# A change to a kernel

A Trainium2 kernel in raw Bass. Each change is traced through the code before it is run; then its result is given, and at the end why.

## The inputs

From the reference program:

~~~python
D_MODEL = 1024
BATCH = 1
SEQ = 256
DEPTH = 1
CHUNK = 64
Q_BLOCK = 128
A_HEADS = 8
A_HEAD_DIM = 64
A_WIDTH = A_HEADS * A_HEAD_DIM
IDX_HEADS = 8
IDX_DIM = 64
IDX_TOPK_MAX = 256
B_HEADS = 4
B_QK_DIM = 64
B_V_DIM = 128
B_QK_WIDTH = B_HEADS * B_QK_DIM
B_WIDTH = B_HEADS * B_V_DIM
MIX_WIDTH = A_WIDTH + B_WIDTH
IN_WIDTH = 3 * A_WIDTH + IDX_HEADS * IDX_DIM + IDX_DIM + IDX_HEADS + 2 * B_QK_WIDTH + 2 * B_WIDTH
REL_BUCKETS = 32
REL_MAX_DIST = 128
N_EXPERTS = 32
TOP_K = 4
D_FF = 1024
SWIGLU_LIMIT = 7.0
SWIGLU_ALPHA = 1.702
ROPE_BASE = 10000.0
RMS_EPS = 1e-5
LN_EPS = 1e-6
kernel_name = "hybrid_dsa_retention_moe_block"
_drawn_inputs = setup_inputs
def setup_inputs(seed: int = 0) -> dict:
    key = jax.random.key(seed)
    ks = jax.random.split(key, 16)
    f32 = jnp.float32
    def nrm(k, shape, scale):
        return jax.random.normal(k, shape, f32) * scale
    return {
        "x": nrm(ks[0], (BATCH, SEQ, D_MODEL), 1.0),
        "norm1_gain": 1.0 + nrm(ks[1], (DEPTH, D_MODEL), 0.02),
        "w_in": nrm(ks[2], (DEPTH, D_MODEL, IN_WIDTH), D_MODEL ** -0.5),
        "rel_bias": nrm(ks[3], (REL_BUCKETS, A_HEADS), 0.5),
        "idx_k_ln_gain": 1.0 + nrm(ks[4], (DEPTH, IDX_DIM), 0.02),
        "idx_k_ln_bias": nrm(ks[5], (DEPTH, IDX_DIM), 0.02),
        "ret_gn_gain": 1.0 + nrm(ks[6], (DEPTH, B_WIDTH), 0.02),
        "w_out": nrm(ks[7], (DEPTH, MIX_WIDTH, D_MODEL), MIX_WIDTH ** -0.5),
        "norm2_gain": 1.0 + nrm(ks[8], (DEPTH, D_MODEL), 0.02),
        "w_router": nrm(ks[9], (DEPTH, D_MODEL, N_EXPERTS), D_MODEL ** -0.5),
        "b_router": nrm(ks[10], (DEPTH, N_EXPERTS), 0.01),
        "w_mlp1": nrm(ks[11], (DEPTH, N_EXPERTS, D_MODEL, 2 * D_FF), D_MODEL ** -0.5),
        "b_mlp1": nrm(ks[12], (DEPTH, N_EXPERTS, 2 * D_FF), 0.01),
        "w_mlp2": nrm(ks[13], (DEPTH, N_EXPERTS, D_FF, D_MODEL), D_FF ** -0.5),
        "b_mlp2": nrm(ks[14], (DEPTH, N_EXPERTS, D_MODEL), 0.01),
        "final_gain": 1.0 + nrm(ks[15], (D_MODEL,), 0.02),
    }
def setup_inputs(seed=0):
    import zlib
    import numpy as np
    out = dict(_drawn_inputs(seed))
    spreads = {}
    factors = {'b_mlp1': 8.0, 'b_mlp2': 8.0, 'final_gain': 2.863}
    for name, (base, spread) in spreads.items():
        noise = np.random.default_rng([zlib.crc32(name.encode()), seed]).standard_normal(out[name].shape)
        drawn = base * np.exp(spread * noise) if base else spread * noise
        out[name] = jnp.asarray(drawn.astype(out[name].dtype))
    for name, factor in factors.items():
        out[name] = (out[name] * factor).astype(out[name].dtype)
    return out
~~~

## The kernel

This version passes the check below. Parts that the changes do not touch are left out, as marked.

~~~python
import numpy as np
import concourse.bass as bass
from concourse import mybir
from contextlib import ExitStack
F32 = mybir.dt.float32
BF16 = mybir.dt.bfloat16
I32 = mybir.dt.int32
ALU = mybir.AluOpType
ACT = mybir.ActivationFunctionType
AX = mybir.AxisListType
P = 128
D = 1024
S = 256
TT = S // P
KD = D // P
CH = 64
AH, DH = 8, 64
BH, BV = 4, 128
TOPK_KEYS = 64
NE, TOPK, FF = 32, 4, 1024
SLOTS = 64
HALVES = 14
# ... lines 23 to 31 left out
REL = 384
# ... lines 33 to 36 left out
def constants():
    ident = np.eye(P, dtype=np.float32)
    inv = (1.0 / (np.float32(10000.0) ** np.linspace(0.0, 1.0, 32, dtype=np.float32))).astype(np.float32)
    ang = np.arange(S, dtype=np.float32)[:, None] * inv[None, :]
    rot = np.stack([np.cos(ang), np.sin(ang)], 1).astype(np.float32)
    rot = rot.reshape(TT, P, 2, 32).transpose(1, 2, 0, 3).reshape(P, 128)
    log_g = np.log(1.0 - 2.0 ** (-5.0 - np.arange(BH, dtype=np.float64)))
    m = np.arange(P)[:, None, None]
    n = np.concatenate([np.arange(S), np.arange(P)])[None, None, :]
# ... lines 46 to 59 stand in the diff
    ctx = ExitStack()
    with ctx:
        def sb(name, shape, dt=F32):
            return ctx.enter_context(nc.sbuf_tensor(name, shape, dt))
        def sem(name):
            return ctx.enter_context(nc.semaphore(name))
        w1r = sb("w1r", [P, 16, 2048])
        w2r = sb("w2r", [P, 4, 2048])
        acc = sb("acc", [P, TT, D])
        hx = sb("hx", [P, 2048])
        arena = sb("arena", [P, 5888])
        bias3 = sb("bias3", [96, 2048], BF16)
# ... lines 72 to 74 left out
        ident, slotn, pick = small[:, 0:128], small[:, 128:192], small[:, 192:224]
# ... lines 76 to 78 left out
        cols = sb("cols", [P, 30])
        G1, GN, G2, LNG, LNB, GQ = 0, 8, 12, 20, 21, 22
        st = sb("st", [P, 112])
# ... lines 82 to 84 left out
        def carve(region, at, shape):
            n = int(np.prod(shape))
            v = region[:, at:at + n]
            if len(shape) == 2:
                v = v.rearrange("p (a b) -> p a b", a=shape[0])
            if len(shape) == 3:
                v = v.rearrange("p (a b c) -> p a b c", a=shape[0], b=shape[1])
            return v
# ... lines 93 to 95 left out
        win = [w1r[:, 2 * i:2 * i + 2, :].rearrange("p a (k n) -> p (a k) n", k=4) for i in range(4)]
        hT = carve(hx, 0, [KD, S])
        xcos, xsin = carve(w2flat, 0, [TT, 512]), carve(w2flat, 1024, [TT, 512])
        qiT = carve(w2flat, 2048, [4, S])
# ... lines 100 to 118 left out
        relT, onehot, relb = carve(arena, 576, [REL]), carve(arena, 1088, [REL]), carve(arena, 1600, [AH])
        L = carve(arena, 2048, [AH, KW])
        bsrc = carve(arena, 2048, [2048])
        gain_rows, ln_rows = carve(arena, 1620, [P]), carve(arena, 1748, [P])
        kiT = carve(arena, 5120, [S])
        zeros = carve(arena, 5120, [S])
        kiw = carve(arena, 5376, [TT, 72])
        kin = carve(arena, 5520, [TT, P])
        x2T = carve(arena, 3840, [KD, S])
        w1_extra = carve(arena, 3840, [2048])
        x2n = carve(arena, 2304, [512])
        wr = carve(arena, 2816, [KD, NE])
        lg, lw = carve(arena, 3072, [TT, 40]), carve(arena, 3152, [TT, 40])
# ... lines 132 to 138 stand in the diff
        gated = carve(arena, 256, [TT, 2, 128])
        hg = carve(arena, 768, [512])
        hgT = carve(arena, 1280, [2, 4, P])
        glu, lin, sig = (carve(arena, 2304 + 512 * i, [512]) for i in range(3))
        ysb = carve(arena, 3840, [2, 512])
        gT = carve(arena, 4864, [2, S])
        actT = carve(arena, 5376, [4, P])
        gT_last = carve(arena, 768, [2, S])
        actT_30 = b2f[:, :].rearrange("p (c n) -> p c n", c=4)
# ... lines 148 to 150 left out
        res = w1r[:, 9:10, :].rearrange("p a (t d) -> p (a t) d", t=TT)
        ps = ctx.enter_context(nc.psum_tensor("ps", [P, 8, 512], F32))
        x_in = [sem(f"x_in{t}") for t in range(TT)]; cols_sb = sem("cols_sb"); small_in = sem("small_in"); rel_in = sem("rel_in"); gain_in = sem("gain_in"); ln_in = sem("ln_in"); rot_in = sem("rot_in")
        wki_in = sem("wki_in"); dec_in = sem("dec_in"); br_in = sem("br_in"); gq_in = sem("gq_in"); rank_in = sem("rank_in"); wr_in = sem("wr_in"); late_consts = sem("late_consts")
        win_in = [sem(f"win_in{i}") for i in range(4)]
        wout_in = sem("wout_in"); w2_whole = sem("w2_whole")
        relT_out = sem("relT_out"); relb_in = sem("relb_in")
        bias_in = sem("bias_in"); b2_in = sem("b2_in"); gates_ready = sem("gates_ready"); bias_part = sem("bias_part"); bias_left = sem("bias_left"); pool_chain = sem("pool_chain")
        squared = sem("squared"); ms_ready = sem("ms_ready"); root_ready = sem("root_ready")
# ... lines 160 to 165 stand in the diff
        kiw_sb = sem("kiw_sb"); kin_ready = sem("kin_ready"); kiT_tr = sem("kiT_tr"); kiT_sb = sem("kiT_sb")
        qi_dve = sem("qi_dve"); qi_act = sem("qi_act")
# ... lines 168 to 176 left out
        exp_done = sem("exp_done"); p_norm = sem("p_norm"); p_tr = sem("p_tr"); pT_act = sem("pT_act"); pT_dve = sem("pT_dve")
        pv_done = sem("pv_done"); mixA_sb = sem("mixA_sb")
# ... lines 179 to 185 stand in the diff
        w1_half = [sem(f"w1_half{i}") for i in range(4)]
        w1_early = sem("w1_early")
        w2_last = [sem(f"w2_last{i}") for i in range(6)]
        w1_used = sem("w1_used"); w2_used = sem("w2_used")
        p_ready = sem("p_ready"); gated_ready = sem("gated_ready"); gathered = sem("gathered")
        hg_sb = sem("hg_sb"); hg_tr = sem("hg_tr"); hgT_sb = sem("hgT_sb"); hgT_part = sem("hgT_part")
        z_read = sem("z_read"); glu_ready = sem("glu_ready");
        prod_ready = sem("prod_ready"); sig_ready = sem("sig_ready"); act_ready = sem("act_ready")
        act_tr = sem("act_tr"); actT_sb = sem("actT_sb"); y_sb = sem("y_sb")
        gT_tr = sem("gT_tr"); gT_sb = sem("gT_sb"); total = [sem(f"total{t}") for t in range(TT)]
        shifted = sem("shifted")
        y_dve = sem("y_dve"); opened = sem("opened"); based = sem("based"); fin_sq = sem("fin_sq"); fin_inv = sem("fin_inv"); fin_root = sem("fin_root"); res_ready = sem("res_ready")
        last_dma = sem("last_dma")
        def z_bank(base, e):
            return 2 if isinstance(base, int) and isinstance(e, int) and e == 1 else 4
        block = ctx.enter_context(nc.Block())
        x_v = x[0].rearrange("(t p) d -> p t d", p=P)
        win_v = w_in[0].rearrange("(k p) n -> p k n", p=P)
        w1_v = w_mlp1[0].rearrange("e (c p i a) f -> e c i p (a f)", c=2, p=P, i=2)
# ... lines 205 to 207 left out
        C_QI, C_QKB, C_VB, C_GB, C_QA, C_KA, C_VA = range(7)
        CHUNK_COL = (1536, 2120, 2632, 3144, 0, 512, 1024)
        @block.sync
        def _(sp):
            def load_win(c):
                if c >= 4:
                    sp.wait_ge(proj_done, c - 2)
                sp.dma_start(win[c % 4], win_v[:, :, CHUNK_COL[c]:CHUNK_COL[c] + 512]).then_inc(win_in[c % 4], 16)
            def load_w1(e, i, pair):
                sp.dma_start(w1r[:, 2 * pair:2 * pair + 2, :].rearrange("p a f -> p (a f)"), w1_v[e, i // 2, i % 2]).then_inc(w1_in[pair], 16)
            def load_w2(e, c):
                sp.dma_start(w2r[:, 2 * c:2 * c + 2, :].rearrange("p a f -> p (a f)"), w2_v[e, c]).then_inc(w2_in[c], 16)
# ... lines 220 to 226 stand in the diff
            sp.dma_start(dec, c_dec.rearrange("p (h n) -> p h n", h=BH)).then_inc(dec_in, 16)
            load_win(3)
            for c in range(4, 7):
                load_win(c)
            for i in range(4):
                sp.dma_start(b2f[32 * i:32 * i + 32, :], b_mlp2[0][:, 512 * (i % 2):512 * (i % 2) + 512]).then_inc(b2_in, 16)
            sp.wait_ge(proj_done, 5)
            load_w1(2, 3, 3)
            sp.wait_ge(proj_done, 6)
# ... lines 236 to 241 left out
            sp.wait_ge(proj_done, 7)
# ... lines 243 to 248 left out
            sp.wait_ge(proj_done, 8)
            load_w1(0, 2, 2)
            sp.dma_start(hx[:, :], w1_v[0, 1, 1, :, 0:2048]).then_inc(w1_in[3], 16)
# ... lines 252 to 258 stand in the diff
            load_w1(1, 3, 7)
            sp.wait_ge(out_mm, 4)
            load_w1(1, 0, 4)
            sp.wait_ge(route_mm, 2)
            sp.dma_start(w1_extra, w1_v[0, 1, 1, :, 2048:4096]).then_inc(w1_in[3], 16)
            def next_half(base, e, par, h):
                sp.wait_ge(w1_used, 8 * base + (8 * (e - 2) + 4 * h + 4))
                at = 8 * par + 4 * h
                sp.dma_start(w1r[:, at:at + 4, :].rearrange("p a f -> p (a f)"), w1_c[e, h]).then_inc(w1_half[2 * par + h], 16)
            def next_w1(base, e, par, pairs=range(4)):
                for i in pairs:
                    sp.wait_ge(w1_used, 8 * base + (8 * (e - 2) + 2 * i + 2))
                    load_w1(e, i, 4 * par + i)
# ... lines 272 to 278 left out
            def last_w2(base):
                for e, at in ((NE - 2, 0), (NE - 1, 4)):
                    sp.wait_ge(w1_used, 8 * base + 8 * (NE - 2) + at + 2)
                    sp.dma_start(w1r[:, at:at + 2, :].rearrange("p a f -> p (a f)"), w2_v[e, 0]).then_inc(w2_last[at // 2], 16)
                    sp.wait_ge(w1_used, 8 * base + 8 * (NE - 2) + at + 4)
                    if at == 0:
                        sp.dma_start(w1r[:, 2:4, :].rearrange("p a f -> p (a f)"), w2_v[e, 1]).then_inc(w2_last[1], 16)
                    else:
                        sp.dma_start(w1r[:, 6, :], w2_v[e, 1, :, 0:2048]).then_inc(w2_last[3], 16)
                        sp.dma_start(w1r[:, 7, 0:1024], w2_v[e, 1, :, 2048:3072]).then_inc(w2_last[4], 16)
                        sp.dma_start(w1r[:, 7, 1024:2048], w2_v[e, 1, :, 3072:4096]).then_inc(w2_last[5], 16)
            def rest_of_sweep(base):
# ... lines 291 to 298 left out
                def by_row(e, par, rows):
                    for k in rows:
                        pair = 4 * par + k // 2
# ... lines 302 to 311 stand in the diff
                next_w2(base, 4)
                with sp.Fori(3, 6) as m:
# ... lines 314 to 325 left out
            sp.wait_ge(sweeps_ready, 1)
            n = sp.value_load(n_sweeps[0:1, 0:1], min_val=1, max_val=SWEEPS)
            with sp.If(n > 1):
                with sp.Fori(1, n) as r:
# ... lines 330 to 333 left out
                    next_w1(base, 1, 1)
                    rest_of_sweep(base)
            sp.wait_ge(w1_used, n * (8 * NE))
            sp.dma_start(fgb, final_gain.rearrange("(a d) -> a d", a=1).to_broadcast((P, D))).then_inc(last_dma, 16)
            out_v = out[0].rearrange("(t p) d -> p t d", p=P)
# ... lines 339 to 346 stand in the diff
            chain = [0]
            def link(ins):
                chain[0] += 1
                ins.then_inc(pool_chain, 1)
                pool.wait_ge(pool_chain, chain[0])
            for half in (slice(0, 64), slice(64, 128)):
                pool.dma_start(ln_rows[0:1, half], idx_k_ln_gain).then_inc(ln_in, 16)
                pool.dma_start(ln_rows[1:2, half], idx_k_ln_bias).then_inc(ln_in, 16)
            pool.dma_start(onehot[0:32, :], c_onehot).then_inc(rel_in, 16)
            pool.dma_start(relb[0:32, :], rel_bias).then_inc(rel_in, 16)
            pool.dma_start(rot, c_rot.rearrange("p (a t n) -> p a t n", a=2, t=TT)).then_inc(rot_in, 16)
            pool.wait_ge(win_in[C_QKB], 16)
# ... lines 359 to 384 left out
        def _(act):
# ... lines 386 to 398 left out
            nc.scalar.activation(st[:, 4:6], st[:, 0:2], ACT.Sqrt, scale=1.0 / D, bias=spare[:, 2:3]).then_inc(root_ready, 1)
            act.wait_ge(norm1_ready, 1)
# ... lines 401 to 412 stand in the diff
            for j in range(4):
# ... lines 414 to 418 left out
            act.wait_ge(proj_done, 3)
            for t in range(TT):
                nc.scalar.activation(qkb[:, t, :], ps[:, t, :], ACT.Copy, scale=st[:, 6 + t:7 + t]).then_inc(qkb_sb, 1)
            act.wait_ge(bias_in, 16)
            nc.scalar.activation(bias3[0:32, :], bsrc[0:32, :], ACT.Copy).then_inc(bias_part, 1)
            act.wait_ge(proj_done, 4)
            for t in range(TT):
                nc.scalar.activation(vb[:, t, :], ps[:, 2 + t, :], ACT.Copy, scale=st[:, 6 + t:7 + t]).then_inc(vb_sb, 1)
            act.wait_ge(qkbT_tr, 1)
            nc.scalar.activation(qbT, ps[:, 4, :].rearrange("p (h n) -> p h n", h=2), ACT.Copy).then_inc(qkbT_sb, 1)
            act.wait_ge(qkbT_tr, 2)
            nc.scalar.activation(kbT, ps[:, 5, :].rearrange("p (h n) -> p h n", h=2), ACT.Copy).then_inc(qkbT_sb, 1)
            act.wait_ge(row_mm, 1)
            nc.scalar.activation(rstd_row, ps[:, 6, 0:S], ACT.Copy).then_inc(row_sb, 1)
            act.wait_ge(bias_left, 1)
            nc.scalar.activation(bias3[32:64, :], bsrc[32:64, :], ACT.Copy).then_inc(bias_part, 1)
# ... lines 435 to 504 left out
            def take_act(base, e, to=actT):
                act.wait_ge(act_tr, base + e + 1)
                nc.scalar.activation(to, ps[:, 7, :].rearrange("p (c n) -> p c n", c=4), ACT.Copy).then_inc(actT_sb, 1)
            def take_y(base, e, par):
# ... lines 509 to 512 left out
                nc.scalar.activation(ysb[hi:hi + 64, 1, :], ps[hi:hi + 64, 6, :], ACT.Copy).then_inc(y_sb, 1)
            def take_y_half(base, e, par, bank):
                act.wait_ge(w2_used, 4 * base + 4 * (e + 1))
                lo = 64 * par
                nc.scalar.activation(ysb[lo:lo + 64, 0, :], ps[lo:lo + 64, bank, :], ACT.Copy).then_inc(y_sb, 1)
            def take_gateT():
                act.wait_ge(first_made, 3)
                nc.scalar.activation(gateT[:, :], ps[:, 0, 0:P], ACT.Copy).then_inc(first_copied, 1)
            def take_gT(half_base, m, to=gT):
                act.wait_ge(gT_tr, half_base + m + 1)
                nc.scalar.activation(to, ps[:, 7, :].rearrange("p (a n) -> p a n", a=2), ACT.Copy).then_inc(gT_sb, 1)
            def step(base, hb, m, par, first=False, last=False):
                e = 2 * m + par
                if not (first and par == 0):
                    sigmoid(base, e - 1)
# ... lines 528 to 533 stand in the diff
                    take_y(base, e - 1, 1 - par)
            def final(base, hb):
                sigmoid(base, NE - 2)
                take_act(base, NE - 2, actT_30)
# ... lines 538 to 541 left out
                nc.scalar.activation(spare[:, 0:1], spare[:, 1:2], ACT.Sqrt)
                take_y_half(base, NE - 2, 0, 4)
                take_y_half(base, NE - 1, 1, 5)
            def sweep(base, hb, start=False):
# ... lines 546 to 553 stand in the diff
                    step(base, hb, m, 1)
                step(base, hb, NE // 2 - 1, 0, last=True)
                final(base, hb)
            sweep(0, 0, start=True)
            act.wait_ge(sweeps_ready, 1)
# ... lines 559 to 562 left out
            def root(t):
                act.wait_ge(fin_sq, t + 1)
                nc.scalar.activation(st[:, 4 + t:5 + t], st[:, t:t + 1], ACT.Sqrt, scale=1.0 / D, bias=spare[:, 2:3]).then_inc(fin_root, 1)
            act.wait_ge(total[0], n)
            nc.scalar.activation(arena[:, 2304:3328], ps[:, 0:2, :].rearrange("p b n -> p (b n)"), ACT.Square,
                                 accum_out=st[:, 0:1]).then_inc(fin_sq, 1)
            root(0)
            act.wait_ge(total[1], n)
            act.wait_ge(fin_inv, 1)
            nc.scalar.activation(arena[:, 2304:3328], ps[:, 2:4, :].rearrange("p b n -> p (b n)"), ACT.Square,
                                 accum_out=st[:, 1:2]).then_inc(fin_sq, 1)
# ... lines 574 to 579 stand in the diff
            chain = [0]
            def link(ins):
                chain[0] += 1
                ins.then_inc(dve_chain, 1)
                dve.wait_ge(dve_chain, chain[0])
            v.memset(spare[:, 1:2], 1.0).then_inc(one_ready, 1)
            v.memset(zeros, 0.0).then_inc(zeros_ready, 1)
# ... lines 587 to 589 left out
            v.tensor_copy(cols[:, 0:20], ps[:, 2, 384:404]).then_inc(cols_sb, 1)
            dve.wait_ge(cols_sb, 1)
            for g in range(4):
                t, k = g // 2, 4 * (g % 2)
                dve.wait_ge(xt_done, g + 1)
                v.tensor_tensor(hT[:, k:k + 4, P * t:P * t + P], ps[:, 4 + g, :].rearrange("p (k n) -> p k n", k=4),
                                cols[:, k:k + 4].rearrange("p (k a) -> p k a", a=1).to_broadcast((P, 4, P)),
                                ALU.mult).then_inc(hT_ready, 1)
            dve.wait_ge(root_ready, 1)
# ... lines 599 to 611 left out
            v.tensor_scalar(st[:, 26:28], mv[:, :, 1], LN_EPS, None, ALU.add).then_inc(ms_ready, 1)
            dve.wait_ge(root_ready, 2)
            link(v.reciprocal(st[:, 30:32], st[:, 28:30]))
            for t in range(TT):
                v.tensor_scalar(kin[:, t, :].rearrange("p (a n) -> p a n", a=2),
                                kiw[:, t, 0:64].rearrange("p (a n) -> p a n", a=1).to_broadcast((P, 2, 64)),
                                mv[:, t, 0:1], st[:, 30 + t:31 + t], ALU.subtract, ALU.mult).then_inc(kin_ready, 1)
# ... lines 619 to 629 stand in the diff
                for t, (a, b) in enumerate(((0, P), (P, KW))):
                    w = kiw[:, t, 64 + h:65 + h]
                    if h == 0:
                        ins = v.tensor_scalar(score[:, a:b], hot[:, a:b], w, None, ALU.mult)
# ... lines 634 to 720 left out
            for g in range(4):
# ... lines 722 to 724 left out
                v.tensor_copy(mixT[:, g, :], ps[:, 6 + g % 2, 0:S]).then_inc(mixA_sb, 1)
            def residual(t, c):
                dve.wait_ge(out_mm, 2 * t + c + 1)
                sl = acc[:, t, 512 * c:512 * c + 512]
                v.tensor_tensor(sl, ps[:, 2 * t + c, :], sl, ALU.add).then_inc(x2_ready, 1)
            def half2(t):
                dve.wait_ge(squared, 3 + 2 * t)
                v.tensor_scalar(st[:, 104 + t:105 + t], st[:, 100 + 2 * t:101 + 2 * t], 1.0 / D, RMS_EPS, ALU.mult, ALU.add).then_inc(first_half, 1)
            def norm2(t):
                dve.wait_ge(root_ready, 4 + t)
# ... lines 735 to 738 left out
            def choose(t):
# ... lines 740 to 742 left out
                link(v.max(top8[:, t, :], lg[:, t, 0:NE]))
                link(v.tensor_copy(largest[:, t, 0:TOPK], top8[:, t, 0:TOPK]))
                link(v.match_replace(lw[:, t, :], largest[:, t, :], lg[:, t, :], TAKEN))
                v.tensor_scalar(chosen[:, t, :], lw[:, t, 0:NE], -3.2e38, None, ALU.is_lt).then_inc(chosen_ready, 1)
# ... lines 747 to 752 stand in the diff
            dve.wait_ge(wr_in, 16)
            v.tensor_tensor(wr, wr, cols[:, G2:G2 + KD].rearrange("p (k a) -> p k a", a=1).to_broadcast((P, KD, NE)),
                            ALU.mult).then_inc(wr_ready, 1)
            dve.wait_ge(proj_done, 8)
# ... lines 757 to 773 left out
            def gates():
                for t in range(TT):
                    dve.wait_ge(ex_done, t + 1)
                    link(v.reciprocal(st[:, 20 + t:21 + t], st[:, 10 + t:11 + t]))
# ... lines 778 to 785 stand in the diff
                v.tensor_scalar(n_sweeps[0:1, 0:1], st[0:1, 80:81], 1.0, None, ALU.add).then_inc(sweeps_ready, 1)
            def one_hot(base, e, par, free=True):
                if free:
                    dve.wait_ge(hg_tr, base + e - 1)
                    dve.wait_ge(w1_used, 8 * base + 8 * (e - 1))
# ... lines 791 to 796 left out
            def take_hgT(base, e, par):
                dve.wait_ge(hg_tr, base + e + 1)
                v.tensor_tensor(hgT[:, par].rearrange("p j (c n) -> p (j c) n", c=2), ps[:, 7, :].rearrange("p (b n) -> p b n", b=8),
                                cols[:, GQ:GQ + 8].rearrange("p (b a) -> p b a", a=1).to_broadcast((P, 8, SLOTS)),
                                ALU.mult).then_inc(hgT_sb, 1)
# ... lines 802 to 883 left out
            with dve.If(n > 1):
                with dve.Fori(1, n) as r:
                    v.tensor_scalar(rank[:, :, :], rank[:, :, :], -float(SLOTS), None, ALU.add).then_inc(shifted, 1)
                    dve.wait_ge(shifted, r)
                    dve.wait_ge(total[1], r)
                    sweep(dve.snap(r * NE), dve.snap(r * (NE // 2)))
            def inverse(t):
                dve.wait_ge(fin_root, t + 1)
                v.reciprocal(st[:, 6 + t:7 + t], st[:, 4 + t:5 + t]).then_inc(fin_inv, 1)
                dve.wait_ge(fin_inv, t + 2)
            def result(t, c):
                v.scalar_tensor_tensor(res[:, t, 512 * c:512 * c + 512], ps[:, 2 * t + c, :], st[:, 6 + t:7 + t],
                                       fgb[:, 512 * c:512 * c + 512], ALU.mult, ALU.mult).then_inc(res_ready, 1)
            dve.wait_ge(last_dma, 16)
            dve.wait_ge(total[1], n)
            v.tensor_tensor(res[:, 1, 512:1024], ps[:, 3, :], fgb[:, 512:1024], ALU.mult).then_inc(fin_inv, 1)
# ... lines 900 to 905 left out
        def _(pe):
            mm = nc.tensor.matmul
# ... lines 908 to 913 stand in the diff
                for g in range(2):
                    for k in range(4):
# ... lines 916 to 921 stand in the diff
                for k in range(KD):
                    ins = mm(ps[:, bank + t, 0:n], hT[:, k, P * t:P * t + P], w[:, k, 0:n], start=(k == 0), stop=(k == KD - 1))
                return ins
            def by_token(w, bank, n):
# ... lines 926 to 928 left out
            def by_head(w, bank):
# ... lines 930 to 934 left out
            def chunk(c, banks, form):
                pe.wait_ge(win_in[c % 4], 16 * (c // 4 + 1))
                ins = form(win[c % 4], banks) if form is by_head else form(win[c % 4], banks, 512)
                ins.then_inc(proj_done, 1)
            pe.wait_ge(wki_in, 16)
            for t in range(TT):
# ... lines 941 to 955 stand in the diff
                b = 4 + 2 * (j % 2)
                if j == 0:
                    pe.wait_ge(kiT_sb, 1)
                    pe.wait_ge(relT_sb, 1)
                    pe.wait_ge(qi_dve, 1)
                    pe.wait_ge(qi_act, 1)
# ... lines 962 to 969 left out
            pe.wait_ge(win_in[C_QKB], 16)
# ... lines 971 to 975 left out
            ins.then_inc(proj_done, 1)
# ... lines 977 to 1036 left out
            ins.then_inc(proj_done, 1)
# ... lines 1038 to 1045 left out
            def values(g):
# ... lines 1047 to 1050 left out
                for i, rows in enumerate(halves):
                    h = 2 * g + i
                    mm(ps[rows, 6 + g % 2, 0:S], va[:, 0, DH * h:DH * h + DH], pT[:, h % 4, 0:S], start=True, stop=False)
                for i, rows in enumerate(halves):
                    h = 2 * g + i
                    ins = mm(ps[rows, 6 + g % 2, P:S], va[:, 1, DH * h:DH * h + DH], pT[:, h % 4, S:KW], start=False, stop=True)
# ... lines 1057 to 1062 stand in the diff
                        pe.wait_ge((pT_act, pT_dve)[h % 2], h // 2)
                    for j in range(3):
                        ins = nc.tensor.transpose(ps[:, 4 + h % 2, P * j:P * j + P], L[:, h, P * j:P * j + P], ident)
                    ins.then_inc(p_tr, 1)
# ... lines 1067 to 1072 stand in the diff
                    ins = mm(ps[:, 2 * t + c, :], mixT[:, k, P * t:P * t + P], wout[:, k, 512 * c:512 * c + 512], start=False, stop=(k == 3))
                if k == 3:
# ... lines 1075 to 1097 left out
            def z_bias(base, e, par, free=True):
                if free:
                    pe.wait_ge(z_read, base + e)
                for n in range(2):
                    for c in range(2):
                        cols_z = bias3[:, 1024 * n:1024 * n + 1024].rearrange("p (q s) -> p q s", s=16)[:, :, 8 * c:8 * c + 8]
                        mm(ps[64 * c:64 * c + 64, z_bank(base, e) + n, :], sel_z[:, par, :], cols_z, start=True, stop=False)
# ... lines 1105 to 1111 left out
            route(0)
            project(1, 1, range(2, 4))
# ... lines 1114 to 1137 stand in the diff
                    for c in range(2):
                        ins = mm(ps[64 * c:64 * c + 64, 7, :], onehotP[:, par, t, :], acc[:, t, 512 * c:512 * c + 512],
# ... lines 1140 to 1146 left out
            def z_rows(base, e, lap, k, par, halves, early=None, row=None):
                if halves and k % 4 == 0:
                    pe.wait_ge(w1_half[2 * par + k // 4], 16 * lap)
                if not halves and k % 2 == 0:
                    pe.wait_ge(w1_in[4 * par + k // 2], 16 * lap + ((32 if row is not None else 16) if par == 0 and k == 6 else 0))
                if early is not None:
                    pe.wait_ge(w1_early, 16 * early)
                for n in range(2):
                    for c in range(2):
                        cols_z = (w1r[:, 8 * par + k, :] if row is None else row)[:, 1024 * n:1024 * n + 1024].rearrange("p (q s) -> p q s", s=16)[:, :, 8 * c:8 * c + 8]
                        ins = mm(ps[64 * c:64 * c + 64, z_bank(base, e) + n, :], hgT[:, par, k % 4, 64 * (k // 4):64 * (k // 4) + 64],
                                 cols_z, start=False, stop=(k == 7))
                ins.then_inc(w1_used, 1)
# ... lines 1160 to 1183 left out
            def down_late(par, row, act, ks, landed, hb, bank):
                for k in ks:
                    if k in landed:
                        pe.wait_ge(w2_last[landed[k]], hb + 16)
                    for c in range(2):
                        at = 64 * (par ^ c)
                        col = 1024 * (k % 2) + 512 * c
                        ins = mm(ps[at:at + 64, bank, :], act[:, k % 4, 64 * (k // 4):64 * (k // 4) + 64],
                                 w1r[:, row + k // 2, col:col + 512], start=(k == 0), stop=(k == 7))
                    if k % 2 == 1:
                        ins.then_inc(w2_used, 1)
            def gate_T():
                pe.wait_ge(gates_ready, TT)
                for i in range(4):
                    ins = mm(ps[32 * i:32 * i + 32, 0, 0:P], gate[:, i // 2, :], ident, start=True, stop=True)
                ins.then_inc(first_made, 1)
# ... lines 1200 to 1211 left out
            def open_sum(t):
                for c in range(2):
                    ins = mm(ps[:, 2 * t + c, :], bias3[:, 0:P], bias3[:, 0:512], start=True, stop=False)
                ins.then_inc(opened, 1)
            def add_expert(t, par, gates, stop=False):
                for c in range(2):
                    at = 64 * (par ^ c)
                    ins = mm(ps[:, 2 * t + c, :], gates[at:at + 64, c, P * t:P * t + P], ysb[at:at + 64, c, :], start=False, stop=stop)
                return ins
# ... lines 1221 to 1227 left out
            def step(base, hb, wb, rb, m, par, first=False, last=False, whole=False):
                e = 2 * m + par
                halves = not (isinstance(m, int) and m < 2)
                if halves:
                    lap = rb * (HALVES - par) + m - 1
                else:
                    lap = rb * (2 + par) + m + 1
                head = first and par == 0
# ... lines 1236 to 1244 stand in the diff
                if not head:
                    gather(base, e + 1, 1 - par)
                if head and isinstance(base, int):
# ... lines 1248 to 1258 left out
                z_rows(base, e, lap, 4, par, halves)
                if par == 1 and not first:
                    scatter(base, hb, m - 1, 1)
                z_rows(base, e, lap, 5, par, halves)
# ... lines 1263 to 1273 stand in the diff
                    pe.wait_ge(y_sb, base + e - 1)
                    pe.wait_ge(gT_sb, hb + m)
                    for t in range(TT):
                        add_expert(t, 0, gT)
                if not head and not last:
                    down(base, wb, e - 1, 1 - par, free=not (first and par == 1), whole=rb * 14 + (e - WHOLE[0]) if whole else None)
            def final(base, hb, wb, rb):
                e, lap = NE - 1, rb * 3 + 3
# ... lines 1282 to 1286 left out
                for k in range(5, 7):
                    z_rows(base, e, lap, k, 1, False)
                gates_T(base, hb, NE // 2 - 1)
                z_rows(base, e, lap, 7, 1, False)
# ... lines 1291 to 1309 stand in the diff
                    add_expert(t, 1, gT_last, stop=True).then_inc(total[t], 1)
            def sweep(base, hb, wb, rb, start=False):
                if not start:
# ... lines 1313 to 1320 stand in the diff
                with pe.Fori(2, 8) as m:
                    step(base, hb, wb, rb, m, 0)
                    step(base, hb, wb, rb, m, 1)
# ... lines 1324 to 1330 left out
            pe.wait_ge(sweeps_ready, 1)
# ... lines 1332 to 1351 left out
~~~

## The check

Each version is built for the chip and then run in the instruction-level simulator with its race detector on. The run must end, and the outputs must be finite and agree with the reference within bounds. A version can fail by a data race, a semaphore race, a deadlock, NaN or inf, wrong values, a read of memory that it has not written, or a refusal by the build. The simulator fills memory that was never written with NaN and refuses most reads of bytes that still belong to an earlier tile.

## Change 1, to the kernel above

~~~diff
--- before.py
+++ after.py
@@ -46,14 +46,14 @@
     dist = n - m
     dec = np.where(dist >= 0, np.exp(log_g[None, :, None] * np.maximum(dist, 0)), 0.0) * 64 ** -0.5
     dec = dec.astype(np.float32).reshape(P, BH * KW)
-    before = (np.arange(P)[:, None] < np.arange(P)[None, :]).astype(np.float32)
+    behind = (np.arange(P)[:, None] > np.arange(P)[None, :]).astype(np.float32)
     ones = np.ones((P, P), np.float32)
     slot = np.tile(np.arange(SLOTS, dtype=np.float32) + FAR, (P, 1))
     pick = (np.arange(P)[:, None] % NE == np.arange(NE)[None, :]).astype(np.float32)
     rel = np.arange(REL) - (S - 1)
     onehot = (t5_bucket(rel)[None, :] == np.arange(32)[:, None]).astype(np.float32)
     return {"c_small": np.concatenate([ident, slot, pick], 1), "c_rot": rot, "c_dec": dec,
-            "c_rank": np.concatenate([before, ones], 1), "c_onehot": onehot}
+            "c_rank": np.concatenate([behind, ones], 1), "c_onehot": onehot}
 def hybrid_block(nc, x, norm1_gain, w_in, rel_bias, idx_k_ln_gain, idx_k_ln_bias, ret_gn_gain, w_out,
                  norm2_gain, w_router, b_router, w_mlp1, b_mlp1, w_mlp2, b_mlp2, final_gain,
                  c_small, c_rot, c_dec, c_rank, c_onehot, out, rel_dram):
@@ -132,7 +132,7 @@
         chosen, ex = carve(arena, 3232, [TT, NE]), carve(arena, 3296, [TT, NE])
         top8, top4 = carve(arena, 3360, [TT, 8]), carve(arena, 3376, [TT, TOPK])
         largest = carve(arena, 3384, [TT, 8])
-        before, ones = carve(arena, 3400, [P]), carve(arena, 3528, [P])
+        behind, ones = carve(arena, 3400, [P]), carve(arena, 3528, [P])
         gain_q = carve(gateT, 0, [2, 4])
         br = carve(gateT, 8, [NE])
         onehotP = carve(arena, 0, [2, TT, SLOTS])
@@ -160,6 +160,7 @@
         eps_ready = sem("eps_ready"); norm1_ready = sem("norm1_ready"); cols_mm = sem("cols_mm")
         diag_ready = sem("diag_ready"); row_mm = sem("row_mm"); row_sb = sem("row_sb")
         first_half = sem("first_half"); norm2_ready = sem("norm2_ready"); first_pick = sem("first_pick"); first_made = sem("first_made"); first_copied = sem("first_copied")
+        win_rest = sem("win_rest")
         xt_done = sem("xt_done"); hT_ready = sem("hT_ready")
         relT_mm = sem("relT_mm"); relT_sb = sem("relT_sb")
         proj_done = sem("proj_done")
@@ -179,7 +180,7 @@
         half_mm = sem("half_mm"); out_mm = sem("out_mm"); x2_ready = sem("x2_ready")
         x2_tr = sem("x2_tr"); x2T_act = sem("x2T_act"); x2T_dve = sem("x2T_dve"); wr_ready = sem("wr_ready"); route_mm = sem("route_mm")
         top_ready = sem("top_ready"); ex_done = sem("ex_done"); chosen_ready = sem("chosen_ready")
-        rank_mm = sem("rank_mm"); count_mm = sem("count_mm"); sweeps_ready = sem("sweeps_ready")
+        rank_mm = sem("rank_mm"); sweeps_ready = sem("sweeps_ready")
         dve_chain = sem("dve_chain")
         w1_in = [sem(f"w1_in{i}") for i in range(8)]
         w2_in = [sem(f"w2_in{i}") for i in range(2)]
@@ -220,7 +221,8 @@
             sp.dma_start(acc[:, 0, :], x_v[:, 0]).then_inc(x_in[0], 16)
             sp.dma_start(acc[:, 1, :], x_v[:, 1]).then_inc(x_in[1], 16)
             sp.dma_start(wki, win_v[:, :, 2048:2120]).then_inc(wki_in, 16)
-            load_win(0)
+            for k, landed in ((0, win_in[C_QI]), (4, win_rest)):
+                sp.dma_start(win[C_QI][:, k:k + 4, :], win_v[:, k:k + 4, CHUNK_COL[C_QI]:CHUNK_COL[C_QI] + 512]).then_inc(landed, 16)
             sp.dma_start(bsrc[0:32, :], b_mlp1[0]).then_inc(bias_in, 16)
             load_win(1)
             load_win(2)
@@ -252,7 +254,7 @@
             sp.wait_ge(half_mm, 1)
             load_w1(1, 1, 5)
             sp.wait_ge(p_tr, AH)
-            sp.dma_start(before, c_rank[:, 0:P]).then_inc(rank_in, 16)
+            sp.dma_start(behind, c_rank[:, 0:P]).then_inc(rank_in, 16)
             sp.dma_start(ones, c_rank[:, P:2 * P]).then_inc(rank_in, 16)
             sp.dma_start(wr, w_router[0].rearrange("(k p) e -> p k e", p=P)).then_inc(wr_in, 16)
             sp.wait_ge(pv_done, 4)
@@ -302,10 +304,17 @@
                         sp.wait_ge(w1_used, 8 * base + 8 * (e - 2) + k + 1)
                         sp.dma_start(w1r[:, 8 * par + k, :], w1_v[e, k // 4, k // 2 % 2, :, 2048 * (k % 2):2048 * (k % 2) + 2048]).then_inc((w1_early, w1_in[pair])[k % 2], 16)
                 by_row(2, 0, range(6))
-                if not isinstance(base, int):
+                if isinstance(base, int):
+                    sp.wait_ge(w1_used, 7)
+                    sp.dma_start(hx[:, :], w1_v[3, 1, 1, :, 2048:4096]).then_inc(w1_early, 16)
+                    by_row(3, 1, range(2))
+                    next_w1(base, 3, 1, range(1, 3))
+                    sp.wait_ge(w1_used, 15)
+                    sp.dma_start(w1r[:, 14, :], w1_v[3, 1, 1, :, 0:2048]).then_inc(w1_in[7], 16)
+                else:
                     next_w1(base, 2, 0, range(3, 4))
-                by_row(3, 1, range(2))
-                next_w1(base, 3, 1, range(1, 4))
+                    by_row(3, 1, range(2))
+                    next_w1(base, 3, 1, range(1, 4))
                 ahead(1, 4, 0)
                 ahead(2, 5, 1)
                 ahead(3, 6, 0)
@@ -339,8 +348,6 @@
             for i, (t, c) in enumerate(((0, 0), (0, 1), (1, 0))):
                 sp.wait_ge(res_ready, i + 1)
                 sp.dma_start(out_v[:, t, 512 * c:512 * c + 512], res[:, t, 512 * c:512 * c + 512]).then_inc(last_dma, 16)
-            sp.wait_ge(fin_root, 3)
-            sp.dma_start(out_v[:, 1, 512:1024], res[:, 1, 512:1024]).then_inc(last_dma, 16)
             sp.wait_ge(last_dma, 80)
         @block.gpsimd
         def _(pool):
@@ -401,12 +408,12 @@
             act.wait_ge(proj_done, 1)
             for t in range(TT):
                 nc.scalar.activation(kiw[:, t, :], ps[:, t, 0:72], ACT.Copy, scale=st[:, 6 + t:7 + t]).then_inc(kiw_sb, 1)
+            act.wait_ge(ms_ready, 1)
+            nc.scalar.activation(st[:, 28:30], st[:, 26:28], ACT.Sqrt).then_inc(root_ready, 1)
             act.wait_ge(relT_mm, 1)
             nc.scalar.activation(relT[0:AH, :], ps[0:AH, 5, 0:REL], ACT.Copy).then_inc(relT_sb, 1)
-            act.wait_ge(ms_ready, 1)
-            nc.scalar.activation(st[:, 28:30], st[:, 26:28], ACT.Sqrt).then_inc(root_ready, 1)
             act.wait_ge(proj_done, 2)
-            nc.scalar.activation(qiT[:, 2:4, :], ps[:, 3, :].rearrange("p (g n) -> p g n", g=2), ACT.Copy).then_inc(qi_act, 1)
+            nc.scalar.activation(qiT[:, 2:4, :], ps[:, 6:8, 0:S], ACT.Copy).then_inc(qi_act, 1)
             act.wait_ge(relT_sb, 1)
             act.dma_start(rel_dram,
                           relT[0:AH, :].rearrange("h (a r) -> h a r", a=1).to_broadcast((AH, P, REL))).then_inc(relT_out, 16)
@@ -528,6 +535,8 @@
                 take_hg(base, e + 1)
                 if not (first and par == 0):
                     take_act(base, e - 1)
+                if par == 1 and first and isinstance(base, int):
+                    take_gateT()
                 if par == 1:
                     take_gT(hb, m)
                 if not (first and par == 0) and not last:
@@ -546,8 +555,6 @@
                 if not start:
                     take_hg(base, 0)
                 step(base, hb, 0, 0, first=True)
-                if start:
-                    take_gateT()
                 step(base, hb, 0, 1, first=True)
                 with act.Fori(1, NE // 2 - 1) as m:
                     step(base, hb, m, 0)
@@ -574,6 +581,8 @@
             root(1)
             act.wait_ge(fin_inv, 3)
             nc.scalar.activation(res[:, 1, 512:1024], res[:, 1, 512:1024], ACT.Copy, scale=st[:, 7:8]).then_inc(fin_root, 1)
+            act.wait_ge(fin_root, 3)
+            act.dma_start(out[0].rearrange("(t p) d -> p t d", p=P)[:, 1, 512:1024], res[:, 1, 512:1024]).then_inc(last_dma, 16)
         @block.vector
         def _(dve):
             v = nc.vector
@@ -619,11 +628,11 @@
             for t in range(TT):
                 link(v.tensor_scalar(kiw[:, t, 64:72], kiw[:, t, 64:72], st[:, 6 + t:7 + t], IDX_SCALE, ALU.mult, ALU.mult))
             dve.wait_ge(relT_mm, 1)
-            link(v.tensor_copy(cols[:, 20:22], ps[:, 5, 400:402]))
+            link(v.tensor_copy(cols[:, 20:22], ps[:, 4, 400:402]))
             dve.wait_ge(proj_done, 2)
-            v.tensor_copy(qiT[:, 0:2, :], ps[:, 2, :].rearrange("p (g n) -> p g n", g=2)).then_inc(qi_dve, 1)
+            v.tensor_copy(qiT[:, 0:2, :], ps[:, 2:4, 0:S]).then_inc(qi_dve, 1)
             dve.wait_ge(kiT_tr, 1)
-            v.tensor_scalar(kiT, ps[:, 4, 0:S], cols[:, LNG:LNG + 1], cols[:, LNB:LNB + 1], ALU.mult, ALU.add).then_inc(kiT_sb, 1)
+            v.tensor_scalar(kiT, ps[:, 5, 0:S], cols[:, LNG:LNG + 1], cols[:, LNB:LNB + 1], ALU.mult, ALU.add).then_inc(kiT_sb, 1)
             for h in range(AH):
                 dve.wait_ge(idx_relu, h // 2 + 1)
                 hot = relu[:, (h // 2) % 2, h % 2, :]
@@ -747,6 +756,8 @@
                 v.tensor_scalar(st[:, 8 + t:9 + t], top8[:, t, 0:1], -1.0, None, ALU.mult).then_inc(top_ready, 1)
             def place(t, mm_done, count):
                 dve.wait_ge(mm_done, count)
+                if t == TT - 1:
+                    v.tensor_tensor(lw[0:1, 0, 0:NE], ps[0:1, 6, 64 + NE:64 + 2 * NE], chosen[0:1, t, :], ALU.add)
                 link(v.scalar_tensor_tensor(rank[:, t, :], ps[:, 6, 64 + NE * t:64 + NE * t + NE], FAR, chosen[:, t, :], ALU.add, ALU.mult))
                 v.tensor_scalar(onehotP[:, 0, t, :], slotn, rank[:, t, 0:1], st[:, 6 + t:7 + t],
                                 ALU.is_equal, ALU.mult).then_inc(first_pick, 1)
@@ -778,8 +789,7 @@
                     v.scalar_tensor_tensor(gate[:, t, :], ex[:, t, :], st[:, 20 + t:21 + t], chosen[:, t, :], ALU.mult, ALU.mult).then_inc(gates_ready, 1)
                     dve.wait_ge(gates_ready, t + 1)
             def count_sweeps():
-                dve.wait_ge(count_mm, 1)
-                link(v.tensor_reduce(st[0:1, 76:77], ps[0:1, 1, 0:NE], AX.X, ALU.max))
+                link(v.tensor_reduce(st[0:1, 76:77], lw[0:1, 0, 0:NE], AX.X, ALU.max))
                 for i in range(1, SWEEPS):
                     link(v.tensor_scalar(st[0:1, 76 + i:77 + i], st[0:1, 76:77], float(SLOTS * i), None, ALU.is_gt))
                 link(v.tensor_reduce(st[0:1, 80:81], st[0:1, 77:76 + SWEEPS], AX.X, ALU.add))
@@ -908,6 +918,9 @@
             pe.wait_ge(zeros_ready, 1)
             for i in range(5):
                 mm(ps[:, 0, 0:S], zeros[:, 0:P], zeros, start=True, stop=True)
+            def keep_busy(n, bank):
+                for i in range(n):
+                    mm(ps[:, bank, :], bias3[:, 0:P], bias3[:, 0:512], start=True, stop=True)
             pe.wait_ge(small_in, 16)
             for t in range(TT):
                 pe.wait_ge(x_in[t], 16)
@@ -916,6 +929,8 @@
                         ins = nc.tensor.transpose(ps[:, 4 + 2 * t + g, P * k:P * k + P], acc[:, t, P * (4 * g + k):P * (4 * g + k) + P], ident)
                     ins.then_inc(xt_done, 1)
                     if t == 0 and g == 0:
+                        for i in range(2):
+                            mm(ps[:, 0, 0:S], zeros[:, 0:P], zeros, start=True, stop=True)
                         pe.wait_ge(gain_in, 48)
                         nc.tensor.transpose(ps[:, 2, 384:404], gain_rows[0:20, :], ident[0:20, 0:20]).then_inc(cols_mm, 1)
             def one_tile(w, bank, n, t):
@@ -941,15 +956,23 @@
                 pe.wait_ge(hT_ready, 2 * t + 2)
                 ins = one_tile(wki, 0, 72, t)
             ins.then_inc(proj_done, 1)
-            pe.wait_ge(rel_in, 32)
-            pe.wait_ge(ln_in, 64)
-            mm(ps[0:AH, 5, 0:REL], relb[0:32, :], onehot[0:32, :], start=True, stop=True)
-            nc.tensor.transpose(ps[:, 5, 400:402], ln_rows[0:2, :], ident[0:2, 0:2]).then_inc(relT_mm, 1)
             pe.wait_ge(cols_sb, 1)
-            chunk(C_QI, 2, by_head)
+            pe.wait_ge(hT_ready, 4)
+            for k in range(KD):
+                if k % 4 == 0:
+                    pe.wait_ge((win_in[C_QI], win_rest)[k // 4], 16)
+                for g in range(4):
+                    ins = mm(ps[:, (2, 3, 6, 7)[g], 0:S], win[C_QI][:, k, P * g:P * g + P], hT[:, k, :], start=(k == 0), stop=(k == KD - 1))
+                if k == 3:
+                    pe.wait_ge(rel_in, 32)
+                    pe.wait_ge(ln_in, 64)
+                    mm(ps[0:AH, 5, 0:REL], relb[0:32, :], onehot[0:32, :], start=True, stop=True)
+                    nc.tensor.transpose(ps[:, 4, 400:402], ln_rows[0:2, :], ident[0:2, 0:2]).then_inc(relT_mm, 1)
+            ins.then_inc(proj_done, 1)
             pe.wait_ge(kin_ready, 2)
-            for t in range(TT):
-                ins = nc.tensor.transpose(ps[:, 4, P * t:P * t + P], kin[:, t, :], ident)
+            pe.wait_ge(relT_sb, 1)
+            for t in range(TT):
+                ins = nc.tensor.transpose(ps[:, 5, P * t:P * t + P], kin[:, t, :], ident)
             ins.then_inc(kiT_tr, 1)
             halves = (slice(0, 64), slice(64, 128))
             def index_scores(j):
@@ -1057,6 +1080,8 @@
                 ins.then_inc(pv_done, 1)
             for g in range(4):
                 for h in (2 * g, 2 * g + 1):
+                    if h == 2:
+                        keep_busy(1, 7)
                     pe.wait_ge(p_norm, h + 1)
                     pe.wait_ge(log_sb, AH)
                     if h >= 2:
@@ -1067,6 +1092,7 @@
                 if g >= 1:
                     values(g - 1)
             values(3)
+            keep_busy(2, 4)
             pe.wait_ge(mixA_sb, 4)
             def project(t, c, ks=range(4)):
                 for k in ks:
@@ -1114,24 +1140,24 @@
             x2_T(1, 0)
             pe.wait_ge(rank_in, 32)
             pe.wait_ge(chosen_ready, 1)
-            mm(ps[:, 6, 64:64 + NE], before, chosen[:, 0, :], start=True, stop=True).then_inc(rank_mm, 1)
+            mm(ps[:, 6, 64:64 + NE], behind, chosen[:, 0, :], start=True, stop=True).then_inc(rank_mm, 1)
             x2_T(1, 1)
             route(1)
             mm(ps[:, 6, 64 + NE:64 + 2 * NE], ones, chosen[:, 0, :], start=True, stop=False)
             gather_first(0)
             pe.wait_ge(chosen_ready, 2)
-            mm(ps[:, 6, 64 + NE:64 + 2 * NE], before, chosen[:, 1, :], start=False, stop=True).then_inc(rank_mm, 1)
+            mm(ps[:, 6, 64 + NE:64 + 2 * NE], behind, chosen[:, 1, :], start=False, stop=True).then_inc(rank_mm, 1)
             pe.wait_ge(bias_part, 3)
             pe.wait_ge(late_consts, 2)
             z_bias(0, 0, 0, free=False)
             gather_first(1).then_inc(first_made, 1)
-            mm(ps[:, 1, 0:NE], ones, chosen[:, 0, :], start=True, stop=False)
-            mm(ps[:, 1, 0:NE], ones, chosen[:, 1, :], start=False, stop=True).then_inc(count_mm, 1)
+            z_bias(0, 1, 1, free=False)
             for i in range(2):
                 pe.wait_ge(first_copied, i + 1)
                 for j in (2 * i, 2 * i + 1):
                     ins = nc.tensor.transpose(ps[:, 7 - i, P * j:P * j + P], hg[:, P * j:P * j + P], ident)
                 ins.then_inc((first_made, hg_tr)[i], 1)
+            keep_busy(1, 0)
             def gather(base, e, par):
                 pe.wait_ge(p_ready, base + e)
                 for t in range(TT):
@@ -1236,9 +1262,10 @@
                 if head and isinstance(base, int):
                     pe.wait_ge(hgT_part, 1)
                 else:
-                    z_bias(base, e, par, free=not first or (par == 1 and not isinstance(base, int)))
+                    if not (first and isinstance(base, int)):
+                        z_bias(base, e, par, free=not first or par == 1)
                     pe.wait_ge(hgT_sb, base + e + 1)
-                z_rows(base, e, lap, 0, par, halves, early=4 * rb + 4 if isinstance(m, int) and (m, par) == (1, 0) else None)
+                z_rows(base, e, lap, 0, par, halves, early=4 * rb + 5 if isinstance(m, int) and (m, par) == (1, 0) else None)
                 z_rows(base, e, lap, 1, par, halves)
                 if par == 0 and not first:
                     pe.wait_ge(gT_sb, hb + m)
@@ -1263,11 +1290,13 @@
                 if not head:
                     act_T(base, e - 1)
                 z_rows(base, e, lap, 6, par, halves, row=hx if head and isinstance(base, int) else None)
+                if par == 1 and first and isinstance(base, int):
+                    gate_T()
                 if par == 1:
                     gates_T(base, hb, m)
                 if head:
                     gather(base, e + 1, 1 - par)
-                z_rows(base, e, lap, 7, par, halves, row=w1_extra if head and isinstance(base, int) else None)
+                z_rows(base, e, lap, 7, par, halves, row=w1_extra if head and isinstance(base, int) else hx if isinstance(base, int) and isinstance(m, int) and (m, par) == (1, 1) else None)
                 if head:
                     gather_T(base, e + 1)
                 if last:
@@ -1291,19 +1320,20 @@
                 down(base, wb, e - 2, 1)
                 pe.wait_ge(gT_sb, hb + NE // 2)
                 act_T(base, e, lin_last)
+                pe.wait_ge(z_read, base + e + 1)
+                down_late(0, 0, actT_30, range(4), {0: 0}, hb, 4)
                 pe.wait_ge(y_sb, base + e - 1)
                 pe.wait_ge(y_dve, 3 * rb + 1)
                 for t in range(TT):
                     add_expert(t, 1, gT)
-                pe.wait_ge(z_read, base + e + 1)
-                down_late(0, 0, actT_30, range(8), {0: 0, 4: 1}, hb, 4)
+                down_late(0, 0, actT_30, range(4, 8), {4: 1}, hb, 4)
                 pe.wait_ge(actT_sb, base + e + 1)
                 down_late(1, 4, actT_last, range(4), {0: 2}, hb, 5)
                 pe.wait_ge(y_sb, base + e)
                 pe.wait_ge(y_dve, 3 * rb + 2)
-                for t in range(TT):
-                    add_expert(t, 0, gT_last)
+                add_expert(0, 0, gT_last)
                 down_late(1, 4, actT_last, range(4, 8), {4: 3, 6: 4, 7: 5}, hb, 5)
+                add_expert(1, 0, gT_last)
                 pe.wait_ge(y_sb, base + e + 1)
                 pe.wait_ge(y_dve, 3 * rb + 3)
                 for t in range(TT):
@@ -1313,8 +1343,6 @@
                     gather(base, 0, 0)
                     gather_T(base, 0)
                 step(base, hb, wb, rb, 0, 0, first=True)
-                if start:
-                    gate_T()
                 step(base, hb, wb, rb, 0, 1, first=True)
                 step(base, hb, wb, rb, 1, 0)
                 step(base, hb, wb, rb, 1, 1)
~~~

### Trace

1. Hunks in order.
- `c_rank`: `before` (k<m) becomes `behind` (k>m); the tile at arena 3400 is renamed.
- Semaphores: `win_rest` in, `count_mm` out.
- SP: chunk QI loads in two halves.
- SP: in sweep 0, expert 3's row 7 goes to `hx` and row 6 to `w1r[:, 14]`.
- The last output DMA moves from SP to ACT.
- ACT: sqrt goes before the relT copy, `qiT` comes from banks 6 and 7, and `take_gateT` moves into step (0,1).
- DVE: LN columns from bank 4, `kiT` from bank 5, `qiT` from banks 2 and 3; counts come from `lw`.
- PE: `keep_busy` on banks 7, 4 and 0, two more `zeros` matmuls, QI over banks 2, 3, 6 and 7.
- PE: expert 1's `z_bias` is early, `gate_T` is moved, `final` is reordered.

2. Ranks. `lhsT=behind` gives out[m] = the number of chosen k>m. Tile 0 therefore gets ranks 0..c0-1. Tile 1 adds `ones`·chosen0, giving c0..c0+c1-1. Ranks stay distinct, so slots are only permuted, and the same one-hot gathers and scatters.
Row 0 of tile 1 holds c0 plus the chosen tokens after token 0, and adding `chosen[0:1, 1, :]` gives the total. That is the quantity the removed two matmuls formed.

3. Is the new `tensor_tensor` legal and ordered? It has one PSUM input and one SBUF input; the Trainium skill's PSUM page allows VectorE at most one tensor input from PSUM. It runs after `dve.wait_ge(mm_done, count)`. It has no increment, but the next DVE instruction is a `link`, whose completion is waited for on the strict-FIFO VectorE queue, before `count_sweeps` reads `lw`.
`lw[0]` was consumed by `choose(0)` earlier on DVE. `lw` (3152 to 3232) lies inside `lin` (2816 to 3328), so `count_sweeps` must precede expert 0's `lin`. `chosen` and `ex`, read by `gates`, lie partly or wholly in that region too, but the call site of `count_sweeps` is left out.

4. Start of PE. The two `zeros` matmuls read arena 5120 to 5376; `kiT` overwrites it only after `kiT_tr`, later on PE. Bank 0 is not yet used by `wki`, whose first matmul starts afresh. This closes.

5. QI loads. `win_in[0]` gets 16 from k 0..3 and `win_rest` gets 16 from k 4..7. PE waits for each at k=0 and k=4. Chunk 4 then takes `win_in[0]` to 32, which is what `16 * (c // 4 + 1)` asks. Its load still waits for `proj_done` 2, after all QI reads.

6. QI banks. Four groups are open at once, one per bank, so no `start` clears another's bits. Bank 2 held the gain columns: `cols_sb` is waited for. Banks 6 and 7 held x transposes: `hT_ready` 4 covers their reads.
relT lands in bank 5 and the LN columns in bank 4, both free by the same wait, so ACT and DVE no longer share a bank there. `kin` transposes reuse bank 5 after `relT_sb`. Index scores at j=0 take banks from 4 on, after `kiT_sb`, which follows DVE's bank 4 and bank 5 reads. `qi_act` and `qi_dve`, waited for at j=0, protect banks 6, 7, 2 and 3.
Group g goes to banks (2,3,6,7)[g], and `qiT[:, 0:2]`/`[2:4]` read them in that order.

7. Does the ACT swap form a cycle? ACT waits for `ms_ready`, which DVE signals before its own `relT_mm` wait. PE reaches `relT_mm` on DMA waits, `cols_sb` and `hT_ready`. `relT_sb` needs only `relT_mm` and the sqrt. PE then waits for `kin_ready` 2, which needs `root_ready` 2. There is no cycle.

8. `keep_busy` at h=2 reads all 96 rows of `bias3` with no wait of its own, while `bias_part` 3 is awaited only later. Rows 0:64 are written by ACT in printed lines before the attention work. The third writer is left out.
`bsrc` (2048 to 4096) shares bytes with `L` (2048 to 5120). PE has already waited for `log_sb` at AH for h=0 and 1, so `L` is complete. A third part derived from `bsrc` must precede that, though this ordering is not printed. The shape is legal: K=96, M=128, N=512, one bank.

9. Banks of `keep_busy`. Bank 7 at h=2 precedes `values(1)`, its next printed writer; its earlier reader is left out, and `p_norm` 2 and `log_sb` AH are the fences printed there. Bank 4 after `values(3)`: `pT` for h=6 had to be copied out of bank 4 before `values(3)` could read it. Bank 0 comes after `first_copied` 2, and its residual was read before `chosen_ready` 2. The next printed use is `gate_T`, on PE.

10. Early `z_bias(0, 1, 1)` writes banks 2 and 3. The residual reads of those banks precede `chosen_ready` 2. The bank of `gather_first` is left out; bank 2 or 3 would be a conflict, because its copies are awaited only afterwards. Step (0,1) skips its own bias through `first and isinstance(base, int)`. For later sweeps `free=not first or par == 1` equals the old value. `bias_part` 3 and `late_consts` 2 are waited for just above.

11. `hx`. SP waits for `w1_used` 7: expert 0's k=6, the reader of `hx`, is done. `w1_early` in sweep 0 is 3 (expert 2, k=0,2,4) + 1 (`hx`) + 1 (expert 3, k=0) = 5, and `early=4*rb+5` asks for 80. Sweep 1 adds 4, giving 9 = 4+5. The last of the five needs `w1_used` 9, before expert 2, so nothing hangs. Each wait equals the whole total, so partial DMA increments cannot satisfy it.
Row 14 waits for 15 (expert 1, k=6) and takes `w1_in[7]` to 32. Expert 3 has lap 0+1+1=2, so 32 is asked. Its k=7 reads `hx`, already covered. Row 15 still holds expert 1 until expert 5's half, which waits for expert 3.

12. `gate_T` now follows `act_T(0)` and z row 6. ACT does `take_act(0)`, `take_gateT`, `take_gT`, the same order as PE's `act_T`, `gate_T`, `gates_T`. Does `open_sum(0)` come before it in step (0,1)? That call is left out; printed `add_expert` calls come no earlier than step (1,0).

13. `final`. Moving `z_read` earlier is harmless: `act_T(e, lin_last)` already needs expert 31's activations. `actT_30`: `take_act(30)` must leave bank 7 before the gate transpose into bank 7, and `gT_sb` for that transpose is waited for, so the ACT copy is complete.
Expert 29's adds read `ysb` rows 64:128 of half 0 and 0:64 of half 1. Expert 31 overwrites those only after `w2_used` of all its `down_late`, later on PE. Expert 30's rows are the other ones, so delaying `add_expert(1, 0, gT_last)` is safe. Sums sit in banks 0 to 3, the `down_late` results in 4 and 5.

14. Tail. ACT waits for `fin_root` 3 (two roots and the copy) before its DMA. `last_dma` is 16 + 48 + 16 = 80, as SP asks. DVE's wait for 16 can be met only by `fgb`, since the other four follow DVE work after that wait.

15. Every printed count and bank handoff holds. The riskiest new access is the unguarded `bias3` read at h=2, closed as far as printed lines go by `pe.wait_ge(log_sb, AH)` over the shared `bsrc`/`L` bytes. The early banks 2 and 3, and bank 7, rest partly on unseen lines. The forecast is a pass.

Verdict before the run: it passes the check (chance of passing: 77 in 100).

### Result

The version failed with a data race.

~~~text
PsumBankConflict: PSUM bank conflict (core 0): PE WRITE(ps) and the earlier PE WRITE(ps) both use PSUM bank 2, partitions 0-31, and nothing orders them: the earlier instruction is PE instruction #2575 and engine PE is only synchronized with PE instructions through #2574. PSUM collision: two Tensor Engine matmuls from different row tiles (stationary operands at SBUF partitions 0 and 64, tiling mode 64x128) write the same PSUM bank quadrant (partitions 0-127 and 0-127) without ordering. The PE array runs different row tiles of one tiling mode concurrently; on trn2 this is NRT error 1004 (PSUM_COLLISION) at 4 or more fp32 columns per matmul and silently wrong sums at 1-2 columns.
Prior Instruction I-3777 :  PE Matmult out=[dt.float32@ps_set+1024:[[4096, 128], [1, 512]]] in=[dt.float32@arena_set+3840:[[5888, 64], [1, 512]], dt.float32@arena_set+896:[[5888, 64], [1, 128]]] start_tensor_calc=False stop_tensor_calc=False tile_size=(64, 128) tile_position=(0, 0) 
Current Instruction I-3783 :  PE Matmult out=[dt.float32@ps_set+1024:[[4096, 128], [1, 512]]] in=[dt.float32@arena_set+380672:[[5888, 64], [1, 512]], dt.float32@arena_set+377728:[[5888, 64], [1, 128]]] start_tensor_calc=False stop_tensor_calc=True tile_size=(64, 128) tile_position=(64, 0) 
~~~

## Trying a fix

The earlier write, I-3777 (PE #2575), is `add_expert(1, 0, gT_last)` at c=0: bank 2, `ysb` rows 0:64. I-3783 is the same bank in `add_expert(1, 1, gT_last, stop=True)`: arena offset 380672 = 64*5888+3840, rows 64:128. These are different row tiles, which queue order does not separate. PE's last fence is `y_sb`; ACT's `take_y_half` waits for `w2_used` from the last `down_late` matmul. The change moved the add behind that matmul, so the fence reaches #2574 only; bank 3 is exposed likewise. The repair must put the add before the increment that ACT counts. Splitting `down_late` after k=5 does so and still leaves the add later than before the change. Expert 29's adds already precede expert 30's last `w2_used`.

~~~diff
--- before.py
+++ after.py
@@ -1333,6 +1333,7 @@
                 pe.wait_ge(y_dve, 3 * rb + 2)
                 add_expert(0, 0, gT_last)
-                down_late(1, 4, actT_last, range(4, 8), {4: 3, 6: 4, 7: 5}, hb, 5)
+                down_late(1, 4, actT_last, range(4, 6), {4: 3}, hb, 5)
                 add_expert(1, 0, gT_last)
+                down_late(1, 4, actT_last, range(6, 8), {6: 4, 7: 5}, hb, 5)
                 pe.wait_ge(y_sb, base + e + 1)
                 pe.wait_ge(y_dve, 3 * rb + 3)
~~~

The k=7 matmul now follows both halves of the delayed add, and its `w2_used` increment leads through `take_y_half` and `y_sb` back to PE before the closing adds, covering banks 2 and 3. The number of increments, the landing waits and the accumulation in bank 5 keep their order, and no space is added. The remaining risk is a later fault in the tail, such as the output DMA moved to ACT, that this stop hid. Chance of passing: 90 in 100.

The patched version passed the check.

The pass confirms that moving the delayed add before the last `w2_used` increment orders banks 2 and 3; the patched version was not run on a chip. This cures the fault: ACT waits for a matmul issued after the add. It gives up only the add's place behind the k=6 and k=7 matmuls. "PE's last fence is `y_sb`" is false: `pe.wait_ge(y_dve, 3 * rb + 3)` follows, and its producer is left out; by the message it too covers no PE instruction after #2574. "The repair must put the add before the increment that ACT counts" is too strong: an increment on the delayed add's last matmul, waited for by PE before the closing adds, would order them too.

## Why change 1 failed

The rule, in the message and the Trainium skill's PSUM page, is that software must order different row tiles of one tiling mode writing one bank × quadrant. Before the change, expert 30's adds for both values of `t` stood ahead of the whole second `down_late` of expert 31, so the wait for its last increment covered them.

The PSUM page measured error 1004 for such writes when they overlap. In the failing version the waits and the two bank 0 and 1 matmuls lie between, and whether the two writes to bank 2, or those to bank 3, overlap on a chip has not been tested.

The trace in hindsight. Step 13 failed. It says "so delaying `add_expert(1, 0, gT_last)` is safe", having checked for that move only the `ysb` rows and that sums and downs use different banks. It used the rows that `at = 64 * (par ^ c)` gives only for the overwriting of `ysb`, and did not see that they are also the row tiles of the two adds. Nor did it ask which semaphore covers the moved add: following `y_sb` to `take_y_half` and its `w2_used` wait shows that the cover ends just before it. All those lines are printed, though the producer of `y_dve` is not, and the PSUM page states the row-tile rule. Step 15's "Every printed count and bank handoff holds" is false for the same reason.

To carry over. When a matmul moves past one whose semaphore increment had ordered it, recompute the row tile, PSUM bank and quadrants of it and of the later matmuls that write them; where row tiles of one tiling mode differ, find a completion wait or an explicit drain between the two that still covers the moved matmul.
